# Planner slot policy (bank claims, out-of-order scratch tiles) and a reworked opening of the first feed-forward block

A Trainium2 kernel in Tile, reviewed for correctness before it was run.

## The reference

~~~python
import math
import jax, jax.numpy as jnp
from jax import lax
import numpy as np
D_MODEL = 1024
BATCH = 1
SEQ = 256
DEPTH = 2
D_MIX = D_MODEL
SSD_INNER = D_MIX // 2
SSD_HEAD_DIM = 64
SSD_HEADS = SSD_INNER // SSD_HEAD_DIM
SSD_GROUPS = 2
SSD_STATE = 128
SSD_CONV = 4
SSD_CHUNK = 128
SSD_XBC = SSD_INNER + 2 * SSD_GROUPS * SSD_STATE
POOL_WIDTH = D_MIX // 4
POOL_GROUPS = 4
POOL_GROUP_DIM = POOL_WIDTH // POOL_GROUPS
ATTN_WIDTH = D_MIX - SSD_INNER - POOL_WIDTH
ATTN_HEAD_DIM = 64
ATTN_HEADS = ATTN_WIDTH // ATTN_HEAD_DIM
ROPE_DIM = ATTN_HEAD_DIM // 4
ROPE_THETA = 500000.0
MOBA_BLOCK = 256
MOBA_TOPK = 3
MOBA_QCHUNK = 64
D_FF = 2816
RMS_EPS = 1e-6
OFF_Z = 0
OFF_XBC = OFF_Z + SSD_INNER
OFF_DT = OFF_XBC + SSD_XBC
OFF_POOL = OFF_DT + SSD_HEADS
OFF_Q = OFF_POOL + POOL_WIDTH
OFF_K = OFF_Q + ATTN_WIDTH
OFF_V = OFF_K + ATTN_WIDTH
IN_COLS = OFF_V + ATTN_WIDTH
kernel_name = "hymba_ssd_pool_moba_macaron"
def _rmsnorm(x, g):
    x32 = x.astype(jnp.float32)
    y = x32 * lax.rsqrt(jnp.mean(x32 * x32, axis=-1, keepdims=True) + RMS_EPS)
    return y.astype(x.dtype) * g
def _swiglu(h, wg, wu, wd):
    return (jax.nn.silu(h @ wg) * (h @ wu)) @ wd
def _partial_rope(t, pos):
    half = ROPE_DIM // 2
    inv_freq = ROPE_THETA ** (-jnp.arange(0, ROPE_DIM, 2, dtype=jnp.float32) / ROPE_DIM)
    ang = pos[:, None] * inv_freq[None, :]
    cos = jnp.cos(ang)[None, :, None, :]
    sin = jnp.sin(ang)[None, :, None, :]
    t32 = t[..., :ROPE_DIM].astype(jnp.float32)
    x1, x2 = t32[..., :half], t32[..., half:]
    rot = jnp.concatenate([x1 * cos - x2 * sin, x2 * cos + x1 * sin], axis=-1).astype(t.dtype)
    return jnp.concatenate([rot, t[..., ROPE_DIM:]], axis=-1)
def _ssd_chunked(xdt, dA, Bm, Cm):
    b, S, H, P = xdt.shape
    G = SSD_GROUPS
    HG = H // G
    N = Bm.shape[-1]
    L = SSD_CHUNK
    nc = S // L
    x = xdt.reshape(b, nc, L, G, HG, P)
    a = dA.reshape(b, nc, L, G, HG).transpose(0, 3, 4, 1, 2)
    Bc = Bm.reshape(b, nc, L, G, N)
    Cc = Cm.reshape(b, nc, L, G, N)
    a_cs = jnp.cumsum(a, axis=-1)
    causal = jnp.tril(jnp.ones((L, L), dtype=bool))
    seg = jnp.exp(jnp.where(causal, a_cs[..., :, None] - a_cs[..., None, :], -jnp.inf))
    cb = jnp.einsum('bclgn,bcsgn->bgcls', Cc, Bc)
    y_diag = jnp.einsum('bgcls,bghcls,bcsghp->bclghp', cb, seg, x)
    decay_in = jnp.exp(a_cs[..., -1:] - a_cs)
    states = jnp.einsum('bclgn,bghcl,bclghp->bcghpn', Bc, decay_in, x)
    chunk_decay = jnp.exp(a_cs[..., -1])
    def step(h, inp):
        st, dec = inp
        return h * dec[..., None, None] + st, h
    h0 = jnp.zeros(states.shape[:1] + states.shape[2:], states.dtype)
    _, prev = lax.scan(step, h0, (jnp.moveaxis(states, 1, 0), jnp.moveaxis(chunk_decay, -1, 0)))
    prev = jnp.moveaxis(prev, 0, 1)
    y_off = jnp.einsum('bclgn,bcghpn,bghcl->bclghp', Cc, prev, jnp.exp(a_cs))
    return (y_diag + y_off).reshape(b, S, H, P)
def _ssd_mixer(z, xbc, dt_raw, conv_w, conv_b, dt_bias, a_log, d_skip, norm_g):
    b, S, C = xbc.shape
    xbc = lax.conv_general_dilated(
        xbc, conv_w[:, None, :], window_strides=(1,), padding=[(SSD_CONV - 1, 0)],
        dimension_numbers=('NWC', 'WIO', 'NWC'), feature_group_count=C)
    xbc = jax.nn.silu(xbc + conv_b)
    gn = SSD_GROUPS * SSD_STATE
    xs = xbc[..., :SSD_INNER].reshape(b, S, SSD_HEADS, SSD_HEAD_DIM)
    Bm = xbc[..., SSD_INNER:SSD_INNER + gn].reshape(b, S, SSD_GROUPS, SSD_STATE)
    Cm = xbc[..., SSD_INNER + gn:].reshape(b, S, SSD_GROUPS, SSD_STATE)
    dt = jax.nn.softplus((dt_raw + dt_bias).astype(jnp.float32))
    A = -jnp.exp(a_log.astype(jnp.float32))
    y = _ssd_chunked(xs * dt[..., None], dt * A, Bm, Cm)
    y = y + d_skip[:, None] * xs
    y = y.reshape(b, S, SSD_INNER).astype(z.dtype)
    return _rmsnorm(y * jax.nn.silu(z), norm_g)
def _pool_mixer(u, pool_w, pool_scale):
    S = u.shape[1]
    c = jnp.cumsum(u.astype(jnp.float32), axis=1)
    t = jnp.arange(1, S + 1, dtype=jnp.float32)
    outs = []
    for g in range(POOL_GROUPS):
        w = 2 ** (g + 1)
        sl = slice(g * POOL_GROUP_DIM, (g + 1) * POOL_GROUP_DIM)
        cg = c[..., sl]
        shifted = jnp.pad(cg, ((0, 0), (w, 0), (0, 0)))[:, :S]
        mean = (cg - shifted) / jnp.minimum(t, float(w))[None, :, None]
        outs.append(jnp.einsum('bsc,cd->bsd', (mean - u[..., sl]).astype(u.dtype), pool_w[g]))
    return jnp.concatenate(outs, axis=-1) * pool_scale
def _moba_attention(q, k, v):
    b, S, H, Dh = q.shape
    q = q.transpose(0, 2, 1, 3)
    k = k.transpose(0, 2, 1, 3)
    v = v.transpose(0, 2, 1, 3)
    nb = -(-S // MOBA_BLOCK)
    sp = nb * MOBA_BLOCK
    topk = min(MOBA_TOPK, nb)
    pad = ((0, 0), (0, 0), (0, sp - S), (0, 0))
    k_pad = jnp.pad(k, pad)
    v_pad = jnp.pad(v, pad)
    kb = k_pad.reshape(b, H, nb, MOBA_BLOCK, Dh)
    vb = v_pad.reshape(b, H, nb, MOBA_BLOCK, Dh)
    k_mean = jnp.mean(kb.astype(jnp.float32), axis=3)
    gate = jnp.einsum('bhsd,bhnd->bhsn', q.astype(jnp.float32), k_mean)
    q_blk = jnp.arange(S) // MOBA_BLOCK
    past = jnp.arange(nb)[None, :] < q_blk[:, None]
    gate = jnp.where(past, gate, -jnp.inf)
    _, sel = lax.top_k(gate, topk)
    sel_valid = sel < q_blk[None, None, :, None]
    nq = S // MOBA_QCHUNK
    def chunks(t):
        return jnp.moveaxis(t.reshape((b, H, nq, MOBA_QCHUNK) + t.shape[3:]), 2, 0)
    bidx = jnp.arange(b)[:, None, None, None]
    hidx = jnp.arange(H)[None, :, None, None]
    scale = Dh ** -0.5
    def attend(args):
        qi, si, vi, ci = args
        start = ci * MOBA_QCHUNK
        q_pos = start + jnp.arange(MOBA_QCHUNK)
        kg = kb[bidx, hidx, si]
        vg = vb[bidx, hidx, si]
        s_sel = jnp.einsum('bhqd,bhqkjd->bhqkj', qi, kg).astype(jnp.float32) * scale
        s_sel = jnp.where(vi[..., None], s_sel, -jnp.inf).reshape(b, H, MOBA_QCHUNK, topk * MOBA_BLOCK)
        own = (start // MOBA_BLOCK) * MOBA_BLOCK
        ko = lax.dynamic_slice_in_dim(k_pad, own, MOBA_BLOCK, axis=2)
        vo = lax.dynamic_slice_in_dim(v_pad, own, MOBA_BLOCK, axis=2)
        s_own = jnp.einsum('bhqd,bhjd->bhqj', qi, ko).astype(jnp.float32) * scale
        k_pos = own + jnp.arange(MOBA_BLOCK)
        s_own = jnp.where(k_pos[None, :] <= q_pos[:, None], s_own, -jnp.inf)
        p = jax.nn.softmax(jnp.concatenate([s_sel, s_own], axis=-1), axis=-1).astype(v.dtype)
        p_sel = p[..., :topk * MOBA_BLOCK].reshape(b, H, MOBA_QCHUNK, topk, MOBA_BLOCK)
        return (jnp.einsum('bhqkj,bhqkjd->bhqd', p_sel, vg)
                + jnp.einsum('bhqj,bhjd->bhqd', p[..., topk * MOBA_BLOCK:], vo))
    out = lax.map(attend, (chunks(q), chunks(sel), chunks(sel_valid), jnp.arange(nq)))
    out = jnp.moveaxis(out, 0, 2).reshape(b, H, S, Dh)
    return out.transpose(0, 2, 1, 3).reshape(b, S, H * Dh)
def _hybrid_mixer(h, w_in, conv_w, conv_b, dt_bias, a_log, d_skip, ssd_norm, pool_w, pool_scale, w_out):
    b, S, _ = h.shape
    proj = h @ w_in
    z = proj[..., OFF_Z:OFF_XBC]
    xbc = proj[..., OFF_XBC:OFF_DT]
    dt_raw = proj[..., OFF_DT:OFF_POOL]
    u = proj[..., OFF_POOL:OFF_Q]
    pos = jnp.arange(S, dtype=jnp.float32)
    q = _partial_rope(proj[..., OFF_Q:OFF_K].reshape(b, S, ATTN_HEADS, ATTN_HEAD_DIM), pos)
    k = _partial_rope(proj[..., OFF_K:OFF_V].reshape(b, S, ATTN_HEADS, ATTN_HEAD_DIM), pos)
    v = proj[..., OFF_V:IN_COLS].reshape(b, S, ATTN_HEADS, ATTN_HEAD_DIM)
    y_ssd = _ssd_mixer(z, xbc, dt_raw, conv_w, conv_b, dt_bias, a_log, d_skip, ssd_norm)
    y_pool = _pool_mixer(u, pool_w, pool_scale).astype(h.dtype)
    y_attn = _moba_attention(q, k, v)
    return jnp.concatenate([y_ssd, y_pool, y_attn], axis=-1) @ w_out
def setup_inputs(seed: int = 0) -> dict:
    key = jax.random.key(seed)
    ks = jax.random.split(key, 24)
    f32 = jnp.float32
    def nrm(k, shape, fan_in):
        return jax.random.normal(k, shape, f32) * fan_in ** -0.5
    def gain(k, shape):
        return 1.0 + 0.05 * jax.random.normal(k, shape, f32)
    u_dt = jax.random.uniform(ks[9], (DEPTH, SSD_HEADS), f32)
    dt0 = jnp.exp(u_dt * (math.log(0.1) - math.log(0.001)) + math.log(0.001))
    dt_bias = dt0 + jnp.log(-jnp.expm1(-dt0))
    a_log = jnp.log(jax.random.uniform(ks[10], (DEPTH, SSD_HEADS), f32, 1.0, 16.0))
    return {
        "x": jax.random.normal(ks[0], (BATCH, SEQ, D_MODEL), f32),
        "ff1_norm_pre": gain(ks[1], (DEPTH, D_MODEL)),
        "ff1_w_gate": nrm(ks[2], (DEPTH, D_MODEL, D_FF), D_MODEL),
        "ff1_w_up": nrm(ks[3], (DEPTH, D_MODEL, D_FF), D_MODEL),
        "ff1_w_down": nrm(ks[4], (DEPTH, D_FF, D_MODEL), D_FF),
        "ff1_norm_post": gain(ks[5], (DEPTH, D_MODEL)),
        "mix_norm_pre": gain(ks[6], (DEPTH, D_MODEL)),
        "w_in": nrm(ks[7], (DEPTH, D_MODEL, IN_COLS), D_MODEL),
        "conv_w": nrm(ks[8], (DEPTH, SSD_CONV, SSD_XBC), SSD_CONV),
        "conv_b": 0.01 * jax.random.normal(ks[11], (DEPTH, SSD_XBC), f32),
        "dt_bias": dt_bias,
        "a_log": a_log,
        "d_skip": gain(ks[12], (DEPTH, SSD_HEADS)),
        "ssd_norm": gain(ks[13], (DEPTH, SSD_INNER)),
        "pool_w": nrm(ks[14], (DEPTH, POOL_GROUPS, POOL_GROUP_DIM, POOL_GROUP_DIM), POOL_GROUP_DIM),
        "pool_scale": gain(ks[15], (DEPTH, POOL_WIDTH)),
        "w_out": nrm(ks[16], (DEPTH, D_MIX, D_MODEL), D_MIX),
        "mix_norm_post": gain(ks[17], (DEPTH, D_MODEL)),
        "ff2_norm_pre": gain(ks[18], (DEPTH, D_MODEL)),
        "ff2_w_gate": nrm(ks[19], (DEPTH, D_MODEL, D_FF), D_MODEL),
        "ff2_w_up": nrm(ks[20], (DEPTH, D_MODEL, D_FF), D_MODEL),
        "ff2_w_down": nrm(ks[21], (DEPTH, D_FF, D_MODEL), D_FF),
        "ff2_norm_post": gain(ks[22], (DEPTH, D_MODEL)),
    }
def reference(x, ff1_norm_pre, ff1_w_gate, ff1_w_up, ff1_w_down, ff1_norm_post,
              mix_norm_pre, w_in, conv_w, conv_b, dt_bias, a_log, d_skip, ssd_norm,
              pool_w, pool_scale, w_out, mix_norm_post,
              ff2_norm_pre, ff2_w_gate, ff2_w_up, ff2_w_down, ff2_norm_post):
    h = x
    for l in range(DEPTH):
        f = _swiglu(_rmsnorm(h, ff1_norm_pre[l]), ff1_w_gate[l], ff1_w_up[l], ff1_w_down[l])
        h = h + 0.5 * _rmsnorm(f, ff1_norm_post[l])
        m = _hybrid_mixer(_rmsnorm(h, mix_norm_pre[l]), w_in[l], conv_w[l], conv_b[l], dt_bias[l],
                          a_log[l], d_skip[l], ssd_norm[l], pool_w[l], pool_scale[l], w_out[l])
        h = h + _rmsnorm(m, mix_norm_post[l])
        f = _swiglu(_rmsnorm(h, ff2_norm_pre[l]), ff2_w_gate[l], ff2_w_up[l], ff2_w_down[l])
        h = h + 0.5 * _rmsnorm(f, ff2_norm_post[l])
    return h
_drawn_inputs = setup_inputs
def setup_inputs(seed=0):
    import zlib
    import numpy as np
    out = dict(_drawn_inputs(seed))
    spreads = {}
    factors = {'conv_b': 4.859}
    for name, (base, spread) in spreads.items():
        noise = np.random.default_rng([zlib.crc32(name.encode()), seed]).standard_normal(out[name].shape)
        drawn = base * np.exp(spread * noise) if base else spread * noise
        out[name] = __import__('jax').numpy.asarray(drawn.astype(out[name].dtype))
    for name, factor in factors.items():
        out[name] = (out[name] * factor).astype(out[name].dtype)
    return out
~~~

## The kernel before

This version passed the check below.

Parts that the change does not touch are left out, as marked.

~~~python
import math
import re
from contextlib import ExitStack
import numpy as np
import concourse.bass as bass
import concourse.tile as tile
from concourse import mybir
from concourse._compat import with_exitstack
F32 = mybir.dt.float32
F32R = mybir.dt.float32r
BF16 = mybir.dt.bfloat16
AF = mybir.ActivationFunctionType
ALU = mybir.AluOpType
AX = mybir.AxisListType
P = 128
D = 1024
S = 256
NT = S // P
DEPTH = 2
KD = D // P
FF = 2816
NU = FF // 256
HEADS = 8
EPS = 1e-6
UNIT = 2048
QDT = 264
PEKEY = 0
PAD, MORE, LATE, SOON = 300.0, 6000.0, 2000.0, 60000.0
TMP, NBUF, ROUNDS = 14, 8, 1
RAW_BUFS = 6
PF, FINE = 2, 'g1 T1 g2'.split()
AHEAD = "".split()
ORDER = "g1 0 T1 g2 1 d u2 T2 d T3 T4".split()
SUMMED = "T3 T2".split()
SPLIT_BUFS = 5
TAIL = 4
FIRST, QUADS, PAIRS = (0, 1), (2, 4, 6, 8), (10,)
C_ID, C_U, C_SGT, C_NEG, C_CNT, C_CS = 0, 128, 256, 384, 512, 1024
C_ALL = C_CS + 2 * 32
V_CW, V_CB, V_PS, V_PW = 0, 32, 40, 42
V_ALL = V_PW + 256
R_DTB, R_AL, R_DS, R_SN = 0, 8, 16, 24
R_ALL = R_SN + 512
GRAIN, LINE, BANKS = 8, 128, ("wk", "acc")
ENGINES = ("vector", "scalar", "tensor", "gpsimd", "sync")
LAG = {("scalar", "vector"): 33.0, ("scalar", "scalar"): 123.0, ("scalar", "gpsimd"): 80.0, ("vector", "scalar"): 33.0,
       ("vector", "vector"): 84.0, ("vector", "gpsimd"): 144.0, ("gpsimd", "gpsimd"): 84.0, ("gpsimd", "vector"): 34.0, ("gpsimd", "scalar"): 34.0,
       ("tensor", "vector"): 0.0, ("tensor", "scalar"): 0.0}
class View:
    def __init__(self, tile, steps, at, rows):
        self.tile, self.steps, self.at, self.rows = tile, steps, at, rows
    def _step(self, name, args, kw, at, rows=None):
        return View(self.tile, self.steps + ((name, args, kw),), at, rows or self.rows)
    def __getitem__(self, key):
        key = key if isinstance(key, tuple) else (key,)
        a, b, _ = key[0].indices(self.rows[1] - self.rows[0])
        return self._step("__getitem__", (key,), {}, self.at[key[1:]], (self.rows[0] + a, self.rows[0] + b))
    def rearrange(self, pattern, **size):
        left, right = (re.findall(r"\([^)]*\)|\w+", x)[1:] for x in pattern.split("->"))
        names = lambda side: [n for x in side for n in x.strip("()").split()]
        assert names(left) == names(right), pattern
        for x, n in zip(left, self.at.shape):
            inner = x.strip("()").split()
            known = math.prod(size[i] for i in inner if i in size)
            for i in inner:
                size.setdefault(i, n // known)
        shape = [math.prod(size[i] for i in x.strip("()").split()) for x in right]
        kw = {k: v for k, v in size.items() if f"{k}" in pattern}
# ... lines 69 to 101 left out
class Queue:
    def __init__(self, plan, engine):
        self.plan, self.engine = plan, engine
    def __getattr__(self, name):
# ... lines 106 to 129 left out
class Planner:
    def __init__(self, slots):
        self.slots = slots
        self.ops, self.tiles, self.count = [], [], {}
        self.vector, self.scalar, self.tensor, self.gpsimd, self.sync = (Queue(self, e) for e in ENGINES)
        self.last_table, self.rush, self.hold = None, False, []
    def tile(self, shape, dtype, tag):
        return Tile(tag, shape, dtype).view()
    def add(self, engine, name, args, kw):
        o = Op()
        o.n, o.engine, o.name, o.args, o.kw = len(self.ops), engine, name, args, kw
# ... lines 141 to 181 left out
    def cost(self, o, views):
# ... lines 183 to 205 left out
        elif e == "scalar" and kind != "dma_start":
            func = o.args[2]
            o.busy = 0.844 * width + (60 if psum else 92)
            o.tail = 100.0
            if any(isinstance(v, View) for v in (o.kw.get("scale"), o.kw.get("bias"))):
                o.busy += 90
            if "accum_out" in o.kw:
                o.busy, o.tail = o.busy + 95, 150.0
            o.kind = {AF.Exp: "exp", AF.Silu: "silu"}.get(func, "any")
        elif o.name == "dma_start":
            x = next(v for _, v in views)
            size = x.cols * 4 * (x.rows[1] - x.rows[0])
            o.kind = "dma"
            o.busy, o.tail = (880.0, size / 210.0) if e == "gpsimd" else (330.0, size / 355.0)
        else:
            o.busy, o.tail = 800.0, 0.0
    def gap(self, p, o, why):
        if why == "ORDER":
            return 0.0
        if p.engine == o.engine and p.kind != "dma":
            return p.busy + p.tail + LAG[p.engine, p.engine] if why == "RAW" and p.engine != "tensor" else 0.0
        if p.kind == "dma":
            return p.tail + (MORE if p.engine == "gpsimd" else 2500.0)
        return p.busy + p.tail + LAG.get((p.engine, o.engine), 55.0)
    def arrange(self, target=None):
        ops = self.ops
        post = [[] for _ in ops]
        for o in ops:
            for p, why in o.pre.items():
                post[p.n].append((o, self.gap(p, o, why) + (PAD if p.engine != "tensor" else 0)))
        if target is None:
            at, target = 0.0, {}
            for o in ops:
                if o.engine == "tensor":
                    target[o.n] = at
                    at += o.busy
        end = max(target.values()) + 10000.0
        for o in reversed(ops):
            o.late = -1e9 if o.rush else min([target.get(o.n, end)] + [q.late - g for q, g in post[o.n]])
        missing = [len(o.pre) for o in ops]
        ready = [0.0] * len(ops)
        hand = {e: [o for o in ops if o.engine == e and not o.pre] for e in ENGINES}
        free = dict.fromkeys(ENGINES, 0.0)
        loads, idle, table = Loads(), 0.0, "any"
        turn = dict.fromkeys(self.slots, 0)
        places = {k: [(0.0, i) for i in range(n)] for k, n in self.slots.items()}
        for t in self.tiles:
            t.left, t.end, t.slot = t.uses, 0.0, None
        order = []
        def earliest(o):
            s = max(free[o.engine], ready[o.n])
            if o.kind == "dma" and not o.rush:
                s = max(s, o.late + idle - SOON)
            seen = {}
            for t in o.tiles:
                if t.slot is not None:
                    continue
                k = seen.get(t.tag, 0)
                seen[t.tag] = k + 1
                if turn[t.tag] + k != t.index or len(places[t.tag]) <= k:
                    return None
                s = max(s, sorted(places[t.tag])[k][0])
            return s
        def pick(e):
            best = [(s, o) for o in hand[e] if (s := earliest(o)) is not None]
            if not best:
                return None
            first = min(s for s, _ in best)
            now = [(o.n if e == "tensor" and PEKEY else o.late, o.n, s, o) for s, o in best if s <= first + 20]
            late, _, s, o = min(now)
            if e != "tensor":
                for sx, x in best:
                    if sx > first + 20 and sx < s + o.busy and x.late < o.late:
                        if max(0.0, s + o.busy - x.late - idle) > max(0.0, sx + x.busy - late - idle):
                            late, s, o = x.late, sx, x
            return s, o
        choice = {}
        dirty = set(ENGINES)
        while len(order) < len(ops):
            for e in ENGINES:
                choice[e] = pick(e)
            s, e = min((c[0], e) for e, c in choice.items() if c)
            o = choice[e][1]
            hand[e].remove(o)
            for t in o.tiles:
                if t.slot is None:
                    places[t.tag].sort()
                    t.slot = places[t.tag].pop(0)[1]
                    turn[t.tag] += 1
            o.start = s
            busy = o.busy
            if o.kind in ("exp", "silu"):
                busy += 1300.0 * (table not in ("any", o.kind))
                table = o.kind
            if o.kind == "dma":
                done = loads.add(1, s + 2800, o.tail) + LATE if e == "gpsimd" else loads.add(0, s + 1500, o.tail) + 1500
            else:
                done = s + busy + o.tail
            if e == "tensor":
                idle += s - free[e]
            free[e] = s + busy
            order.append(o)
            for q, g in post[o.n]:
                why = q.pre[o]
                r = done + LAG.get((e, q.engine), 55.0)
                if why == "ORDER":
                    r = s
                elif q.engine == e and o.kind != "dma":
                    r = done + LAG[e, e] if why == "RAW" and e != "tensor" else s
                ready[q.n] = max(ready[q.n], r)
                missing[q.n] -= 1
                if not missing[q.n]:
                    hand[q.engine].append(q)
            for t in o.tiles:
                t.left -= 1
                t.end = max(t.end, done)
                if not t.left:
                    places[t.tag].append((t.end + 55.0, t.slot))
        self.order, self.total = order, max(free.values())
        return {o.n: o.start for o in ops if o.engine == "tensor"}
    def emit(self, nc, sbuf, tiny, psum):
        put = lambda x: x.place() if isinstance(x, View) else x
        for o in self.order:
            for t in o.tiles:
                if t.real is None:
                    n, size = math.prod(t.shape[1:]), mybir.dt.size(t.dtype)
                    small = n * size < 4 * LINE
                    pool = psum if t.tag in BANKS else tiny if small else sbuf
                    pad = 0 if small else -n % (LINE // size)
                    x = pool.tile([t.shape[0], n + pad], t.dtype, tag=t.tag, name=f"{t.tag}{t.index}", bufs=self.slots[t.tag])
                    x = x[:, :n]
                    if len(t.shape) == 3:
                        x = x.rearrange("p (a b) -> p a b", a=t.shape[1])
                    t.real = x
            getattr(getattr(nc, o.engine), o.name)(*map(put, o.args), **{k: put(v) for k, v in o.kw.items()})
class Weights:
    def __init__(self, nc):
        self.nc, self.units, self.raw, self.jobs, self.parts = nc, [], {}, [], {}
        self.loaded = self.split = 0
    def unit(self, src, cols=UNIT, add=()):
        self.units.append((src, cols, add))
        return len(self.units) - 1
    def job(self, unit, sum_of=None, free=(), pieces=1, add=()):
        self.jobs.append((unit, sum_of, free, pieces, add))
        return len(self.jobs) - 1
    def plan(self, src, cols=UNIT, pieces=1):
        u = self.unit(src, cols)
        return self.job(u, free=(u,), pieces=pieces)
    def load(self):
        i = self.loaded
        src, cols, add = self.units[i]
        t = self.nc.tile([P, KD * QDT], F32, "raw")
# ... lines 358 to 363 left out
        self.loaded += 1
    def get(self, i):
        while i >= self.split:
            u, sum_of = self.jobs[self.split][:2]
# ... lines 368 to 371 left out
    def split_next(self):
# ... lines 373 to 375 left out
        hi, lo = self.parts[i] = [nc.tile([P, KD * QDT], F32R, x) for x in ("hi", "lo")]
        step = cols // pieces
        for c in range(0, cols, step):
            s = slice(c, c + step)
            if sum_of:
                x, op, y = sum_of
                nc.vector.tensor_tensor(raw[:, s], self.raw[x][:, s], self.raw[y][:, s], op=op)
            nc.scalar.activation(hi[:, s], raw[:, s], AF.Copy)
            nc.vector.tensor_tensor(lo[:, s], raw[:, s], hi[:, s].bitcast(F32), op=ALU.subtract)
        for v, src in add:
            nc.gpsimd.dma_start(self.raw[v][:, :cols], src, accum_op=ALU.add)
        for v in free:
            del self.raw[v]
        self.split += 1
    def done(self, i):
        del self.parts[i]
@with_exitstack
def hybrid_trunk_kernel(ctx: ExitStack, tc: tile.TileContext, a, out: bass.AP):
    slots = dict(raw=RAW_BUFS, hi=SPLIT_BUFS, lo=SPLIT_BUFS, t=TMP, n=NBUF, wk=4, acc=4)
    nc = Planner(slots)
    def keep(shape, dtype, name):
        slots[name] = 1
        return nc.tile(shape, dtype, name)
    def buf(dtype=F32, n=512, tag="t"):
        return nc.tile([P, n], dtype, tag)
    def tiny(n):
        slots[f"s{n}"] = 2 if n > 64 else 12
        return nc.tile([P, n], F32, f"s{n}")
    def bank(tag="wk"):
        return nc.tile([P, 512], F32, tag)
    def banks2():
        return [bank("acc"), bank("acc")]
    W = Weights(nc)
    h = keep([P, NT, D], F32, "h")
    nc.rush = True
    for i in range(2):
        nc.sync.dma_start(h[:, 0, i * 512 : (i + 1) * 512], a["x"][:P, i * 512 : (i + 1) * 512])
    grow = buf(tag="n")
    for i in range(2):
        nc.scalar.dma_start(grow[64 * i : 64 * i + 1], a["gains"][0, 0:1, i * 512 : (i + 1) * 512])
    nc.rush = False
    cst = keep([P, C_ALL], F32, "cst")
    ident = keep([P, P], F32, "ident")
    nc.gpsimd.memset(ident, 1.0)
    nc.gpsimd.affine_select(ident, ident, pattern=[[-1, P]], compare_op=ALU.is_equal, fill=0.0, base=0, channel_multiplier=1)
    upper = cst[:, C_U : C_U + P]
    after = cst[:, C_SGT : C_SGT + P]
    cnt = cst[:, C_CNT : C_CNT + 512]
    halfexp = keep([P, 1], F32, "halfexp")
    nc.gpsimd.memset(halfexp, -0.5)
    after_r = keep([P, P], F32R, "after_r")
    ident_b, neg_b = (keep([P, P], BF16, f"b{i}") for i in range(2))
    zeros = buf(BF16, 512, "n")
    nc.vector.memset(zeros, 0.0)
    ones = buf(n=P, tag="n")
    nc.vector.memset(ones, 1.0)
    warm = bank()
    for _ in range(6):
        nc.tensor.matmul(warm, zeros[:, :P], zeros, start=True, stop=True)
    def more_constants():
        nc.sync.dma_start(cst, a["consts"])
        nc.scalar.activation(after_r, after, AF.Copy)
        nc.scalar.activation(ident_b, cst[:, C_ID : C_ID + P], AF.Copy)
        nc.scalar.activation(neg_b, cst[:, C_NEG : C_NEG + P], AF.Copy)
    gains = keep([P, 2, D], F32, "gains")
    xT = [keep([P, KD, S], F32R, f"xT{i}") for i in range(2)]
    def load_gain(which, l, n):
        row = a["gains"][l, n : n + 1, :]
        nc.sync.dma_start(gains[:, which, :], row.to_broadcast([P, D]))
    def split_into(dst, at, src_f32):
        hi, lo = dst[0][at], dst[1][at]
        nc.scalar.activation(hi, src_f32, AF.Copy)
        nc.vector.tensor_tensor(lo, src_f32, hi.bitcast(F32), op=ALU.subtract)
    def rsqrt_sum(ssq, eps):
        v, r = tiny(1), tiny(1)
        nc.vector.tensor_scalar(v, ssq[0], eps, None, op0=ALU.add)
        for s in ssq[1:]:
            w = tiny(1)
            nc.scalar.activation(w, s, AF.Identity, bias=v)
            v = w
        nc.gpsimd.tensor_tensor(r, v, halfexp, op=ALU.pow)
        return r
    def square_sum(x, n, gain=1.0):
        junk, ssq = buf(BF16, 512, "n"), tiny(1)
        nc.scalar.activation(junk, x, AF.Square, scale=1.0 / (gain * math.sqrt(n)), accum_out=ssq)
        return ssq
    def post(t, f, gain, store=None):
        fg = [buf(tag="n"), buf(tag="n")]
        def scaled(i):
            nc.vector.tensor_tensor(fg[i], f[i], gains[:, 1, i * 512 : (i + 1) * 512], op=ALU.mult)
        ssq = [square_sum(f[0], D, gain)]
        scaled(0)
        ssq.append(square_sum(f[1], D, gain))
        r = rsqrt_sum(ssq, EPS / (gain * gain))
        scaled(1)
        for i in range(2):
            s = slice(i * 512, (i + 1) * 512)
            nc.vector.scalar_tensor_tensor(h[:, t, s], fg[i], r, h[:, t, s], op0=ALU.mult, op1=ALU.add)
            if store:
                store(t, s)
    def pre_scale(t, gain=None):
        r = rsqrt_sum([square_sum(h[:, t, i * 512 : (i + 1) * 512], D) for i in range(2)], EPS)
        xn = [buf(tag="n"), buf(tag="n")]
        for i in range(2):
            s = slice(i * 512, (i + 1) * 512)
            nc.vector.scalar_tensor_tensor(xn[i], h[:, t, s], r, gain[i] if gain else gains[:, 0, s], op0=ALU.mult, op1=ALU.mult)
        return xn
    def pre_turn(t, xn, left=None, late=False):
        turned = []
        for i in range(2):
            ps = bank()
            for k in range(4):
                nc.tensor.transpose(ps[:, k * P : (k + 1) * P], xn[i][:, k * P : (k + 1) * P], ident)
            at = (slice(None), slice(4 * i, 4 * i + 4), slice(t * P, (t + 1) * P))
            split_into(xT, at, ps.rearrange("p (k n) -> p k n", k=4))
            turned.append(ps)
        def keep():
            for i in range(2):
                left[i] = buf()
                nc.scalar.activation(left[i], turned[i], AF.Copy)
        if left is None:
            return
        if t == 0:
            return keep if late else keep()
        def part(name, x):
            left[name] = (buf(F32R, tag="n"), buf(F32R, tag="n"))
            split_into(left[name], (slice(None), slice(None)), x)
            left[name] = [y.rearrange("p (k n) -> p k n", k=4) for y in left[name]]
        s1, s3 = buf(), buf()
        x11, x12 = left.pop(0), left.pop(1)
        nc.scalar.activation(s1, turned[1], AF.Copy)
        nc.vector.tensor_tensor(s1, turned[0], s1, op=ALU.subtract)
        part("S1", s1)
        nc.vector.tensor_tensor(s3, x11, turned[0], op=ALU.subtract)
        nc.vector.tensor_tensor(x11, s1, x11, op=ALU.subtract)
        part("S2", x11)
        part("S3", s3)
        nc.vector.tensor_tensor(x12, x12, x11, op=ALU.add)
        part("S4", x12)
        for i, (name, k, t_) in enumerate((("X11", 0, 0), ("X12", 4, 0), ("X22", 4, 1))):
            left[name] = [x[:, k : k + 4, t_ * P : (t_ + 1) * P] for x in xT]
    def mm_feat(ps, u, c, x=xT, ncols=256):
        hi, lo = (w[:, : KD * ncols].rearrange("p (k n) -> p k n", k=KD) for w in W.get(u))
        s = slice(c, c + P)
        for i, (w, y) in enumerate(((hi, x[0]), (hi, x[1]), (lo, x[0]))):
            for k in range(KD):
                nc.tensor.matmul(ps, w[:, k, s], y[:, k, :], start=i == 0 and k == 0, stop=i == 2 and k == KD - 1)
    def mm_tok(ps, u, t, ncols=256):
        hi, lo = (w[:, : KD * ncols].rearrange("p (k n) -> p k n", k=KD) for w in W.get(u))
        s = slice(t * P, (t + 1) * P)
        for i, (x, w) in enumerate(((xT[0], hi), (xT[0], lo), (xT[1], hi))):
            for k in range(KD):
                nc.tensor.matmul(ps, x[:, k, s], w[:, k, :], start=i == 0 and k == 0, stop=i == 2 and k == KD - 1)
    def mm_half(ps, us, t, pin=False):
        for h, u in enumerate(us):
            hi, lo = (w[:, :UNIT].rearrange("p (k n) -> p k n", k=4) for w in W.get(u))
            x = [y[:, 4 * h : 4 * h + 4, t * P : (t + 1) * P] for y in xT]
            parts = [(k, i) for i in range(3) for k in range(4)]
            for n, (k, i) in enumerate(parts):
                y, w = ((x[0], hi), (x[0], lo), (x[1], hi))[i]
                nc.tensor.matmul(ps, y[:, k, :], w[:, k, :], start=h == 0 and n == 0,
                                     stop=h == 1 and n == len(parts) - 1)
            if t == NT - 1:
                W.done(u)
    def mm_rows(acc, u, t, xs, first, last):
        hi, lo = (w[:, :UNIT].rearrange("p (j n) -> p j n", j=2) for w in W.get(u))
        s = slice(t * P, (t + 1) * P)
        xh, xl = (x.rearrange("p (j n) -> p j n", j=2) for x in xs)
        parts = [(j, i, b) for i in range(3) for j in range(2) for b in range(2)]
        if last:
            parts.sort(key=lambda p: p[2])
        for j, i, b in parts:
            x, w = ((xh, hi), (xh, lo), (xl, hi))[i]
            nc.tensor.matmul(acc[b], x[:, j, s], w[:, j, b * 512 : (b + 1) * 512],
                             start=first and j == 0 and i == 0, stop=last and j == 1 and i == 2)
    def plan_ffn(l, n):
        p = {}
        def down(i):
            p["d", i] = W.plan(a[f"ff{n}_d"][l, i])
        def pair(i):
            for k in "gu":
                p[k, i] = W.plan(a[f"ff{n}_{k}"][l, PAIRS.index(i)])
        def block(i, src, before):
            names = "g1 u1 g2 u2".split()
            S_ = dict(zip(names, (src[k] for k in range(4))))
            chain, sums, base = {"T1": "u1", "T2": "u2", "T4": "g2"}, {"T1": ("g1",), "T2": ("T1",), "T4": ("T2",)}, {}
            steps = [s for s in ORDER if s not in "01"]
            u, left = {}, list(before)
            def unit(k, key=None, add=()):
                key = key or k
                if key not in u:
                    u[key] = W.unit(S_[k], add=add)
                return u[key]
            jobs = []
            uses = {}
            for s in steps:
                if s == "d":
                    jobs.append((s, None, None, None))
                    continue
                if s == "g1":
                    k, y = "g1", None
# ... lines 577 to 595 left out
            for n, (s, k, y, z) in enumerate(jobs):
# ... lines 597 to 600 left out
                for x in (k, y):
                    if x:
                        if "+" in x:
                            v, w = x.split("+")
                            unit(v, x, add=(S_[w],))
                        else:
                            unit(x)
                free = tuple(u[x] for x in (k, y) if x and uses[x] == n)
                add = []
                if s in order[:3]:
                    t = order[order.index(s) + 1]
                    if t in SUMMED and not (t == "T1" and "T1" in AHEAD):
                        add.append((u[k], S_[chain[t]]))
                if s == "T1" and "T3" in SUMMED:
                    add.append((u["u1"], S_["u2"]))
                p[s, i] = W.job(u[k], (u[k], ALU.add, u[y]) if y else None, free=free, add=add, pieces=PF if i == QUADS[0] and s in FINE else 1)
            assert not left
        for i in range(2):
            for k in range(2):
                p["f", i, k] = W.plan(a[f"ff{n}_f"][l, 2 * i + k], pieces=4)
        before = list(FIRST)
        for i in range(2, NU):
# ... lines 623 to 627 left out
            elif i in QUADS:
                block(i, a[f"ff{n}_q"][l, QUADS.index(i)], before)
                before = [i, i + 1]
        for b in before:
            down(b)
        return p
    def gate(pg, pu):
        s = buf()
        nc.scalar.activation(s, pg, AF.Silu)
        hf = buf()
        nc.vector.tensor_tensor(hf, pu, s, op=ALU.mult)
        return hf
    def ffn_first(t, p, pin=False):
        ps = [bank(), bank()]
        for i in range(2):
            mm_half(ps[i], [p["f", i, k] for k in range(2)], t, pin)
        hf = gate(*ps)
        return hf
    def turn_h(t, hf, hT):
        ps = bank()
        for k in range(4):
            nc.tensor.transpose(ps[:, k * P : (k + 1) * P], hf[:, k * P : (k + 1) * P], ident)
        ps = ps.rearrange("p (k n) -> p k n", k=4)
        for i in range(2):
            dst = [x.rearrange("p (j n) -> p j n", j=2) for x in hT[i]]
            split_into(dst, (slice(None), slice(None), slice(t * P, (t + 1) * P)), ps[:, 2 * i : 2 * i + 2, :])
    def ffn_pair(i, p, turn):
        pg, pu = bank(), bank()
        for ps, k in ((pg, "g"), (pu, "u")):
            for j in range(2):
                mm_feat(ps[:, j * 256 : (j + 1) * 256], p[k, i], j * P)
            W.done(p[k, i])
            turn(1 if k == "g" else 0)
        hf = gate(pg, pu)
        hT = (buf(F32R), buf(F32R))
        split_into(hT, (slice(None), slice(None)), hf)
        return hT
    def product(ps, left, job, first):
        hi, lo = (w[:, :UNIT].rearrange("p (k n) -> p k n", k=4) for w in W.get(job))
        parts = [(k, i) for i in range(3) for k in range(4)]
        for n, (k, i) in enumerate(parts):
            x, w = ((left[0], hi), (left[0], lo), (left[1], hi))[i]
            nc.tensor.matmul(ps, x[:, k, :], w[:, k, :], start=first and n == 0, stop=n == len(parts) - 1,
                             skip_group_check=not first)
        W.done(job)
    def ffn_quad(i, p, left, turn, downs):
        downs = list(downs)
        pa = pb = pc = pd = h0 = h1 = done = None
        for s in ORDER:
            if s in "01":
                turn(int(s))
            elif s == "d":
                if downs:
                    downs.pop(0)()
            elif s == "g1":
                pa = bank()
                product(pa, left["X11"], p[s, i], True)
            elif s == "T1":
                pc = bank()
                product(pc, left["S1"], p[s, i], True)
                h1 = buf()
                nc.scalar.activation(h1, pc, AF.Copy)
            elif s == "T2":
                product(pb, left["S2"], p[s, i], False)
                pd = bank()
                nc.scalar.activation(pd, pb, AF.Copy)
                w2 = buf()
                nc.scalar.activation(w2, pb, AF.Copy)
                nc.vector.tensor_tensor(pc, pc, w2, op=ALU.subtract)
                if done:
                    nc.vector.tensor_tensor(h0, pc, h0, op=ALU.mult)
            elif s == "T3":
                product(pd, left["S3"], p[s, i], False)
                nc.vector.tensor_tensor(h1, h1, pd, op=ALU.subtract)
            elif s == "g2":
                pb = bank()
                nc.scalar.activation(pb, pa, AF.Copy)
                product(pa, left["X12"], p[s, i], False)
                h0 = buf()
                nc.scalar.activation(h0, pa, AF.Silu)
            elif s == "T4":
                product(pd, left["X22"], p[s, i], False)
                nc.scalar.activation(w2, pd, AF.Silu)
                nc.vector.tensor_tensor(h1, h1, w2, op=ALU.mult)
            elif s == "u2":
                product(pc, left["S4"], p[s, i], False)
                done = True
                if pd is not None:
                    nc.vector.tensor_tensor(h0, pc, h0, op=ALU.mult)
        assert not downs
        return [h0, h1]
    def ffn(l, n, p, gain, turned, left, next_left, before_next, last, later=None):
        acc = [None, None]
        hT = {}
        hf = [ffn_first(0, p, pin=later is not None)]
        turned()
        hf.append(ffn_first(1, p))
        def down(i, t):
            if acc[t] is None:
                acc[t] = banks2()
            mm_rows(acc[t], p["d", i], t, hT[i], i == 0, i == NU - 1)
        def both(i):
            down(i, 0)
            if i < NU - TAIL:
                down(i, 1)
                W.done(p["d", i])
        before = list(FIRST)
        for i in range(2, NU):
            if i not in QUADS + PAIRS:
                continue
            if hf:
                for b in before:
                    hT[b] = (buf(F32R), buf(F32R))
            def turn(t):
                if hf:
                    turn_h(t, hf[t], [hT[b] for b in before])
            if i in PAIRS:
                hT[i] = ffn_pair(i, p, turn)
                for b in before:
                    both(b)
                hf, before = None, [i]
            else:
                hf = ffn_quad(i, p, left, turn, [lambda b=b: both(b) for b in before])
                before = [i, i + 1]
            if later:
                later()
                later = None
        for b in before:
            both(b)
        post(0, acc[0], gain, before_next if last else None)
        xn0 = None if last else before_next(0)
        for i in range(NU - TAIL, NU):
            if i == NU - 1 and not last:
# ... lines 761 to 780 left out
    def mixer(l, p, turned, next_left, before_next):
# ... lines 782 to 785 left out
        qk, v, dtr = [], [], keep([P, NT, HEADS], F32, "dtr")
        def first(t):
            pq, pkv = bank(), bank()
            last = t == NT - 1
# ... lines 790 to 929 left out
        for g in range(2):
            B_, C_ = conv["B"][:, g * 256 : (g + 1) * 256], conv["C"][:, g * 256 : (g + 1) * 256]
# ... lines 932 to 966 left out
        def pool_means():
# ... lines 968 to 987 left out
            return d
        def rows_out(ps, scale=None):
            dst = (buf(F32R), buf(F32R))
            if scale is None:
# ... lines 992 to 1068 left out
        carry()
        pp = bank("acc")
        pw = vec[:, V_PW : V_PW + 256].rearrange("p (j n) -> p j n", j=2)
        for j in range(2):
            nc.tensor.matmul(pp[:, j * 256 : (j + 1) * 256], pw[:, j, :], d[:, j, :], start=True, stop=True)
        y_pool = rows_out(pp, vec[:, V_PS : V_PS + 2])
        y1 = scan(1)
        yn1 = gated(1, y1, sz1)
        acc = [banks2(), banks2()]
        mm_rows(acc[0], p["wa"], 0, y_attn, True, False)
        gated_turn(0, yn0)
        mm_rows(acc[0], p["wp"], 0, y_pool, False, False)
        mm_rows(acc[0], p["ws0"], 0, y_ssd[0], False, False)
        mm_rows(acc[0], p["ws1"], 0, y_ssd[1], False, True)
        gated_turn(1, yn1)
        post(0, acc[0], 1.0)
        xn0 = before_next(0)
        mm_rows(acc[1], p["wa"], 1, y_attn, True, False)
        W.done(p["wa"])
        mm_rows(acc[1], p["wp"], 1, y_pool, False, False)
        W.done(p["wp"])
        mm_rows(acc[1], p["ws0"], 1, y_ssd[0], False, False)
        W.done(p["ws0"])
        pre_turn(0, xn0, left=next_left)
        mm_rows(acc[1], p["ws1"], 1, y_ssd[1], False, True)
        W.done(p["ws1"])
        post(1, acc[1], 1.0)
        xn1 = before_next(1)
        return lambda: pre_turn(1, xn1, left=next_left)
    plans = []
    for l in range(DEPTH):
        plans.append((plan_ffn(l, 1), plan_mix(l), plan_ffn(l, 2)))
    nc.sync.dma_start(h[:, 1, :], a["x"][P:, :])
    gain = banks2()
    for i in range(2):
        r = slice(64 * i, 64 * i + 1)
        nc.tensor.matmul(gain[i], ones[r], grow[r], start=True, stop=True)
    nc.rush = True
    xn0 = pre_scale(0, gain)
    nc.rush = False
    left = {}
    pre_turn(0, xn0, left=left)
    xn1 = pre_scale(1, gain)
    turned = lambda: pre_turn(1, xn1, left=left)
    def later():
        more_constants()
        load_gain(1, 0, 1)
        load_gain(0, 0, 2)
    for l in range(DEPTH):
        def step(n):
            def f(t):
                r = pre_scale(t)
                if t == 1:
                    load_gain(1, l + n // 3, 2 * (n % 3) + 1)
                    if 3 * l + n + 1 < 3 * DEPTH:
                        load_gain(0, l + (n + 1) // 3, 2 * ((n + 1) % 3))
                return r
            return f
        def store(t, s):
            nc.sync.dma_start(out[t * P : (t + 1) * P, s], h[:, t, s])
        f1, mx, f2 = plans[l]
        end = l == DEPTH - 1
        turned = ffn(l, 1, f1, 0.5, turned, left, None, step(1), False, None if l else later)
        left = {}
        turned = mixer(l, mx, turned, left, step(2))
        left, now = None if end else {}, left
        turned = ffn(l, 2, f2, 0.5, turned, now, left, store if end else step(3), end)
    best, target = None, None
    for _ in range(ROUNDS):
        target = nc.arrange(target)
        if best is None or nc.total < best[0]:
            best = nc.total, nc.order
    nc.order = best[1]
    sbuf = ctx.enter_context(tc.tile_pool(name="sbuf", bufs=1))
    small = ctx.enter_context(tc.tile_pool(name="small", bufs=1))
    psum = ctx.enter_context(tc.tile_pool(name="psum", bufs=1, space=bass.MemoryType.PSUM))
# ... lines 1145 to 1212 left out
def kernel(**inputs):
# ... lines 1214 to 1218 left out
    for name, x in _layout(inputs).items():
        x = np.ascontiguousarray(x)
        arrays[f"in_{name}"] = x
        aps[name] = nc.dram_tensor(f"in_{name}", x.shape, mybir.dt.from_np(x.dtype), kind="ExternalInput").ap()
    out = nc.dram_tensor("out_0", (S, D), F32, kind="ExternalOutput").ap()
# ... lines 1224 to 1228 left out
~~~

## The change

The change shortens the start of the kernel and gives the list scheduler more freedom. Users of a `wk` PSUM bank now inherit urgency from the tile that will want the bank four places later, and `t` and `n` scratch tiles may be placed ahead of their turn when enough slots remain for those they overtake. At the start, both token tiles of x are loaded first, their transposes move to the `acc` banks, and the first feed-forward unit interleaves both token tiles over each weight job. The Strassen-like sums of the left operand are postponed until after the gates.

~~~diff
--- before.py
+++ after.py
@@ -26,8 +26,10 @@
 QDT = 264
 PEKEY = 0
 PAD, MORE, LATE, SOON = 300.0, 6000.0, 2000.0, 60000.0
 TMP, NBUF, ROUNDS = 14, 8, 1
+CLAIM = "wk".split()
+SKIP = "t n".split()
 RAW_BUFS = 6
 PF, FINE = 2, 'g1 T1 g2'.split()
 AHEAD = "".split()
 ORDER = "g1 0 T1 g2 1 d u2 T2 d T3 T4".split()
@@ -239,16 +241,30 @@
                 if o.engine == "tensor":
                     target[o.n] = at
                     at += o.busy
         end = max(target.values()) + 10000.0
+        users, line = {}, {}
+        for o in ops:
+            for t in o.tiles:
+                if t not in users:
+                    users[t] = []
+                    line.setdefault(t.tag, []).append(t)
+                users[t].append(o)
+        for tag, tiles in line.items():
+            if tag in CLAIM:
+                for old, new in zip(tiles, tiles[self.slots[tag]:]):
+                    first = users[new][0]
+                    for o in users[old]:
+                        if o.n < first.n:
+                            post[o.n].append((first, self.gap(o, first, "WAR") + (PAD if o.engine != "tensor" else 0)))
         for o in reversed(ops):
             o.late = -1e9 if o.rush else min([target.get(o.n, end)] + [q.late - g for q, g in post[o.n]])
         missing = [len(o.pre) for o in ops]
         ready = [0.0] * len(ops)
         hand = {e: [o for o in ops if o.engine == e and not o.pre] for e in ENGINES}
         free = dict.fromkeys(ENGINES, 0.0)
         loads, idle, table = Loads(), 0.0, "any"
-        turn = dict.fromkeys(self.slots, 0)
+        turn, taken = dict.fromkeys(self.slots, 0), {k: set() for k in self.slots}
         places = {k: [(0.0, i) for i in range(n)] for k, n in self.slots.items()}
         for t in self.tiles:
             t.left, t.end, t.slot = t.uses, 0.0, None
         order = []
@@ -261,9 +277,10 @@
                 if t.slot is not None:
                     continue
                 k = seen.get(t.tag, 0)
                 seen[t.tag] = k + 1
-                if turn[t.tag] + k != t.index or len(places[t.tag]) <= k:
+                ahead = t.index - turn[t.tag] - sum(turn[t.tag] < i < t.index for i in taken[t.tag])
+                if len(places[t.tag]) <= max(k, ahead) or ahead > k and t.tag not in SKIP:
                     return None
                 s = max(s, sorted(places[t.tag])[k][0])
             return s
         def pick(e):
@@ -290,9 +307,12 @@
             for t in o.tiles:
                 if t.slot is None:
                     places[t.tag].sort()
                     t.slot = places[t.tag].pop(0)[1]
-                    turn[t.tag] += 1
+                    taken[t.tag].add(t.index)
+                    while turn[t.tag] in taken[t.tag]:
+                        taken[t.tag].remove(turn[t.tag])
+                        turn[t.tag] += 1
             o.start = s
             busy = o.busy
             if o.kind in ("exp", "silu"):
                 busy += 1300.0 * (table not in ("any", o.kind))
@@ -305,9 +325,11 @@
                 idle += s - free[e]
             free[e] = s + busy
             order.append(o)
             for q, g in post[o.n]:
-                why = q.pre[o]
+                why = q.pre.get(o)
+                if why is None:
+                    continue
                 r = done + LAG.get((e, q.engine), 55.0)
                 if why == "ORDER":
                     r = s
                 elif q.engine == e and o.kind != "dma":
@@ -407,10 +429,12 @@
         return [bank("acc"), bank("acc")]
     W = Weights(nc)
     h = keep([P, NT, D], F32, "h")
     nc.rush = True
-    for i in range(2):
-        nc.sync.dma_start(h[:, 0, i * 512 : (i + 1) * 512], a["x"][:P, i * 512 : (i + 1) * 512])
+    for t in range(NT):
+        for i in range(2):
+            s = slice(i * 512, (i + 1) * 512)
+            nc.sync.dma_start(h[:, t, s], a["x"][t * P : (t + 1) * P, s])
     grow = buf(tag="n")
     for i in range(2):
         nc.scalar.dma_start(grow[64 * i : 64 * i + 1], a["gains"][0, 0:1, i * 512 : (i + 1) * 512])
     nc.rush = False
@@ -422,8 +446,10 @@
     after = cst[:, C_SGT : C_SGT + P]
     cnt = cst[:, C_CNT : C_CNT + 512]
     halfexp = keep([P, 1], F32, "halfexp")
     nc.gpsimd.memset(halfexp, -0.5)
+    eps = keep([P, 1], F32, "eps")
+    nc.gpsimd.memset(eps, EPS)
     after_r = keep([P, P], F32R, "after_r")
     ident_b, neg_b = (keep([P, P], BF16, f"b{i}") for i in range(2))
     zeros = buf(BF16, 512, "n")
     nc.vector.memset(zeros, 0.0)
@@ -441,11 +467,14 @@
     xT = [keep([P, KD, S], F32R, f"xT{i}") for i in range(2)]
     def load_gain(which, l, n):
         row = a["gains"][l, n : n + 1, :]
         nc.sync.dma_start(gains[:, which, :], row.to_broadcast([P, D]))
-    def split_into(dst, at, src_f32):
+    def split_into(dst, at, src_f32, vector=False):
         hi, lo = dst[0][at], dst[1][at]
-        nc.scalar.activation(hi, src_f32, AF.Copy)
+        if vector:
+            nc.vector.tensor_copy(hi, src_f32)
+        else:
+            nc.scalar.activation(hi, src_f32, AF.Copy)
         nc.vector.tensor_tensor(lo, src_f32, hi.bitcast(F32), op=ALU.subtract)
     def rsqrt_sum(ssq, eps):
         v, r = tiny(1), tiny(1)
         nc.vector.tensor_scalar(v, ssq[0], eps, None, op0=ALU.add)
@@ -473,22 +502,28 @@
             nc.vector.scalar_tensor_tensor(h[:, t, s], fg[i], r, h[:, t, s], op0=ALU.mult, op1=ALU.add)
             if store:
                 store(t, s)
     def pre_scale(t, gain=None):
-        r = rsqrt_sum([square_sum(h[:, t, i * 512 : (i + 1) * 512], D) for i in range(2)], EPS)
+        if gain and t:
+            junk, ssq, v, r = buf(BF16, D, "n"), tiny(1), tiny(1), tiny(1)
+            nc.scalar.activation(junk, h[:, t, :], AF.Square, scale=1.0 / math.sqrt(D), accum_out=ssq)
+            nc.scalar.activation(v, ssq, AF.Identity, bias=eps)
+            nc.gpsimd.tensor_tensor(r, v, halfexp, op=ALU.pow)
+        else:
+            r = rsqrt_sum([square_sum(h[:, t, i * 512 : (i + 1) * 512], D) for i in range(2)], EPS)
         xn = [buf(tag="n"), buf(tag="n")]
         for i in range(2):
             s = slice(i * 512, (i + 1) * 512)
             nc.vector.scalar_tensor_tensor(xn[i], h[:, t, s], r, gain[i] if gain else gains[:, 0, s], op0=ALU.mult, op1=ALU.mult)
         return xn
-    def pre_turn(t, xn, left=None, late=False):
+    def pre_turn(t, xn, left=None, late=False, tag="wk", first=False):
         turned = []
         for i in range(2):
-            ps = bank()
+            ps = bank(tag)
             for k in range(4):
                 nc.tensor.transpose(ps[:, k * P : (k + 1) * P], xn[i][:, k * P : (k + 1) * P], ident)
             at = (slice(None), slice(4 * i, 4 * i + 4), slice(t * P, (t + 1) * P))
-            split_into(xT, at, ps.rearrange("p (k n) -> p k n", k=4))
+            split_into(xT, at, ps.rearrange("p (k n) -> p k n", k=4), first and i == 0)
             turned.append(ps)
         def keep():
             for i in range(2):
                 left[i] = buf()
@@ -500,21 +535,23 @@
         def part(name, x):
             left[name] = (buf(F32R, tag="n"), buf(F32R, tag="n"))
             split_into(left[name], (slice(None), slice(None)), x)
             left[name] = [y.rearrange("p (k n) -> p k n", k=4) for y in left[name]]
-        s1, s3 = buf(), buf()
-        x11, x12 = left.pop(0), left.pop(1)
-        nc.scalar.activation(s1, turned[1], AF.Copy)
-        nc.vector.tensor_tensor(s1, turned[0], s1, op=ALU.subtract)
-        part("S1", s1)
-        nc.vector.tensor_tensor(s3, x11, turned[0], op=ALU.subtract)
-        nc.vector.tensor_tensor(x11, s1, x11, op=ALU.subtract)
-        part("S2", x11)
-        part("S3", s3)
-        nc.vector.tensor_tensor(x12, x12, x11, op=ALU.add)
-        part("S4", x12)
-        for i, (name, k, t_) in enumerate((("X11", 0, 0), ("X12", 4, 0), ("X22", 4, 1))):
-            left[name] = [x[:, k : k + 4, t_ * P : (t_ + 1) * P] for x in xT]
+        def sums():
+            s1, s3 = buf(), buf()
+            x11, x12 = left.pop(0), left.pop(1)
+            nc.scalar.activation(s1, turned[1], AF.Copy)
+            nc.vector.tensor_tensor(s1, turned[0], s1, op=ALU.subtract)
+            part("S1", s1)
+            nc.vector.tensor_tensor(s3, x11, turned[0], op=ALU.subtract)
+            nc.vector.tensor_tensor(x11, s1, x11, op=ALU.subtract)
+            part("S2", x11)
+            part("S3", s3)
+            nc.vector.tensor_tensor(x12, x12, x11, op=ALU.add)
+            part("S4", x12)
+            for i, (name, k, t_) in enumerate((("X11", 0, 0), ("X12", 4, 0), ("X22", 4, 1))):
+                left[name] = [x[:, k : k + 4, t_ * P : (t_ + 1) * P] for x in xT]
+        return sums if late else sums()
     def mm_feat(ps, u, c, x=xT, ncols=256):
         hi, lo = (w[:, : KD * ncols].rearrange("p (k n) -> p k n", k=KD) for w in W.get(u))
         s = slice(c, c + P)
         for i, (w, y) in enumerate(((hi, x[0]), (hi, x[1]), (lo, x[0]))):
@@ -525,19 +562,21 @@
         s = slice(t * P, (t + 1) * P)
         for i, (x, w) in enumerate(((xT[0], hi), (xT[0], lo), (xT[1], hi))):
             for k in range(KD):
                 nc.tensor.matmul(ps, x[:, k, s], w[:, k, :], start=i == 0 and k == 0, stop=i == 2 and k == KD - 1)
-    def mm_half(ps, us, t, pin=False):
+    def mm_quarter(ps, u, h, t, order=(0, 1, 2), last=True):
+        hi, lo = (w[:, :UNIT].rearrange("p (k n) -> p k n", k=4) for w in W.get(u))
+        x = [y[:, 4 * h : 4 * h + 4, t * P : (t + 1) * P] for y in xT]
+        parts = [(k, i) for i in order for k in range(4)]
+        for n, (k, i) in enumerate(parts):
+            y, w = ((x[0], hi), (x[0], lo), (x[1], hi))[i]
+            nc.tensor.matmul(ps, y[:, k, :], w[:, k, :], start=h == 0 and n == 0 and i == 0,
+                             stop=h == 1 and n == len(parts) - 1 and last)
+        if t == NT - 1 and last:
+            W.done(u)
+    def mm_half(ps, us, t):
         for h, u in enumerate(us):
-            hi, lo = (w[:, :UNIT].rearrange("p (k n) -> p k n", k=4) for w in W.get(u))
-            x = [y[:, 4 * h : 4 * h + 4, t * P : (t + 1) * P] for y in xT]
-            parts = [(k, i) for i in range(3) for k in range(4)]
-            for n, (k, i) in enumerate(parts):
-                y, w = ((x[0], hi), (x[0], lo), (x[1], hi))[i]
-                nc.tensor.matmul(ps, y[:, k, :], w[:, k, :], start=h == 0 and n == 0,
-                                     stop=h == 1 and n == len(parts) - 1)
-            if t == NT - 1:
-                W.done(u)
+            mm_quarter(ps, u, h, t)
     def mm_rows(acc, u, t, xs, first, last):
         hi, lo = (w[:, :UNIT].rearrange("p (j n) -> p j n", j=2) for w in W.get(u))
         s = slice(t * P, (t + 1) * P)
         xh, xl = (x.rearrange("p (j n) -> p j n", j=2) for x in xs)
@@ -636,13 +675,28 @@
         nc.scalar.activation(s, pg, AF.Silu)
         hf = buf()
         nc.vector.tensor_tensor(hf, pu, s, op=ALU.mult)
         return hf
-    def ffn_first(t, p, pin=False):
+    def ffn_first(t, p):
         ps = [bank(), bank()]
         for i in range(2):
-            mm_half(ps[i], [p["f", i, k] for k in range(2)], t, pin)
+            mm_half(ps[i], [p["f", i, k] for k in range(2)], t)
         hf = gate(*ps)
+        return hf
+    def ffn_both(p, turned):
+        ps = [[], []]
+        for i in range(2):
+            for t in range(NT):
+                ps[t].append(bank())
+            for k in range(2):
+                for order in ((0, 2), (1,)):
+                    for t in range(NT):
+                        mm_quarter(ps[t][i], p["f", i, k], k, t, order, order == (1,))
+                        if turned:
+                            sums = turned()
+                            turned = None
+        hf = [gate(*ps[t]) for t in range(NT)]
+        sums()
         return hf
     def turn_h(t, hf, hT):
         ps = bank()
         for k in range(4):
@@ -718,11 +772,14 @@
         return [h0, h1]
     def ffn(l, n, p, gain, turned, left, next_left, before_next, last, later=None):
         acc = [None, None]
         hT = {}
-        hf = [ffn_first(0, p, pin=later is not None)]
-        turned()
-        hf.append(ffn_first(1, p))
+        if later:
+            hf = ffn_both(p, turned)
+        else:
+            hf = [ffn_first(0, p)]
+            turned()
+            hf.append(ffn_first(1, p))
         def down(i, t):
             if acc[t] is None:
                 acc[t] = banks2()
             mm_rows(acc[t], p["d", i], t, hT[i], i == 0, i == NU - 1)
@@ -1097,20 +1154,19 @@
         return lambda: pre_turn(1, xn1, left=next_left)
     plans = []
     for l in range(DEPTH):
         plans.append((plan_ffn(l, 1), plan_mix(l), plan_ffn(l, 2)))
-    nc.sync.dma_start(h[:, 1, :], a["x"][P:, :])
     gain = banks2()
     for i in range(2):
         r = slice(64 * i, 64 * i + 1)
         nc.tensor.matmul(gain[i], ones[r], grow[r], start=True, stop=True)
     nc.rush = True
     xn0 = pre_scale(0, gain)
     nc.rush = False
     left = {}
-    pre_turn(0, xn0, left=left)
+    pre_turn(0, xn0, left=left, tag="acc", first=True)
     xn1 = pre_scale(1, gain)
-    turned = lambda: pre_turn(1, xn1, left=left)
+    turned = lambda: pre_turn(1, xn1, left=left, late=True, tag="acc")
     def later():
         more_constants()
         load_gain(1, 0, 1)
         load_gain(0, 0, 2)
~~~

## The check

The check is the build for the chip, then a run in the instruction-level simulator with its race detector on. The run must end, and the outputs must be finite and agree with the reference within bounds. The ways it can end:

A. it passes
B. a data race: two accesses to the same memory (SBUF, PSUM or DRAM) that nothing orders, a PSUM bank conflict among them
C. a semaphore race: a wait that different increments can meet, or an increment or clear that is not ordered with a wait and can change what the wait sees
D. deadlock or hang: instructions wait on each other for ever, whether the build finds the cycle, the simulator stops, or the run times out
E. NaN or inf turns up in an output or on the way
F. wrong values: finite, but they differ from the reference by more than the check allows
G. a read of memory that was never written or still holds another tile's data, or an access out of bounds
H. the build refuses the kernel: no space, an operand or instruction that the hardware rules do not allow, or a check of the builder such as low-precision accumulation
I. the chip stops the program with an error

## The review, before the run

**Slot order in the planner (deadlock).** `ahead` counts untaken tiles of lower index. A `t` or `n` tile may jump only if `len(places)` exceeds `max(k, ahead)`, so at least `ahead` slots stay free. Take the highest tile taken so far: every lower untaken tile still has a slot. The earliest unscheduled op therefore always finds room, provided program order fits. For other tags, `ahead > k` gives the old in-order rule. Emission calls `pool.tile` in planner order, and a slot returns only after the last use is ordered, so Tile sees a feasible serial order.

**Program order fits.**
- `wk`: `warm` is dead before `ffn_both` takes its four banks, exactly four slots.
- `acc`: `gain` takes two and `pre_turn(0)` takes two. `gain` dies in `pre_scale(1, gain)`, then `pre_turn(1)` takes two. The first `banks2()` of `down` can use tile 0's pair, and the second follows `sums()`.
- `n`: S1 to S4 in hi and lo fill exactly eight slots, as before. `xn1` dies at its transposes.

**Claim edges.** They are added only for `o.n < first.n`, so the reversed `late` pass sees a computed `q.late`. In the scheduling loop, `q.pre.get(o)` skips pure claims. If `o` is also a true predecessor of `first`, `post[o.n]` holds the pair twice and `missing` drops twice, which could release `first` one dependency early. This place deserves the least trust.

It needs an op that uses a bank exactly four tiles back and directly feeds the first op on the new bank. A quad takes pa, turn0, pc, pb, turn1, pd as 0 to 5, and the next quad takes 6 to 11.
- Turn0' (7) claims against pb (3), but h0's last writer reads pc (2).
- Turn1' (10) claims against pa' (6), but h1's last writer uses no `wk` bank directly.
- pb' and pd' begin with copies whose predecessor is a matmul on another bank.
- After `ffn_first`, pa claims against tile 1's transpose bank, but X11 reads tile 0 columns.
- In `ffn_both` the banks are 1 to 4 and turn0 is 6. It claims against 2, while hf0 comes from 3.

No collision appears there. The mixer is only partly shown. A duplicate there also needs another predecessor not yet ordered when `first` starts.

**`ffn_both` and `mm_quarter`.** Orders `(0, 2)` and `(1,)` cover all three hi/lo products. `start` is true once per bank (h 0, n 0, i 0), and `stop` once, at h 1 with `last`. `W.done` runs after tile 1's final part, and jobs are fetched in planned order. `turned()` is recorded after tile 0's first quarter and before tile 1 reads `xT`. `sums()` runs before any quad reads `left`.

**Written bits.** `product(pb, ...)` and `product(pd, ...)` accumulate onto ScalarE-written banks, so the bits must already be set. The Trainium skill's "PSUM — Partial Sum Buffer" says ScalarE writes do not change them and a first matmul clears a whole bank. In the new opening all four `wk` banks carry complete 512-column groups. pb should inherit the second gate's bank, which frees before turn0's bank. pd should follow pa. A transpose bank ahead of pb or pd would be dangerous, but the expected order avoids it.

**`pre_scale(1, gain)`.** One 1024-column square with scale 1/sqrt(D) gives the mean, and `bias=eps` adds EPS. The BF16 junk is 2048 bytes, the existing `n` slot size. `eps` is memset before use.

**`split_into(..., vector=True)`.** VectorE already writes F32R in `lo`. The copy should round on output, and `lo` subtracts what was stored. If it did not round, only half of one token tile would lose precision.

**Space and inputs.** `eps` adds one tiny tile, and SBUF is tight. All four x pieces are loaded once, and the old tile 1 load is removed.

Chances: A 0.77, B 0.01, C 0.01, D 0.04, E 0.02, F 0.06, G 0.05, H 0.03, I 0.01.

Forecast: A.

## The result

The version gave wrong values.

~~~text
output 0 (1, 256, 1024): relative error 5.450e-01 (under 2e-2 is asked for); farthest at (0, 208, 638): 0.08848831057548523 for -7.477590560913086
~~~

## The repair

A later version passed the same check. Against the failing version:

~~~diff
--- before.py
+++ after.py
@@ -22,19 +22,19 @@
 NU = FF // 256
 HEADS = 8
 EPS = 1e-6
 UNIT = 2048
 QDT = 264
 PEKEY = 0
 PAD, MORE, LATE, SOON = 300.0, 6000.0, 2000.0, 60000.0
 TMP, NBUF, ROUNDS = 14, 8, 1
 CLAIM = "wk".split()
-SKIP = "t n".split()
+SKIP = "".split()
 RAW_BUFS = 6
 PF, FINE = 2, 'g1 T1 g2'.split()
 AHEAD = "".split()
 ORDER = "g1 0 T1 g2 1 d u2 T2 d T3 T4".split()
 SUMMED = "T3 T2".split()
 SPLIT_BUFS = 5
 TAIL = 4
 FIRST, QUADS, PAIRS = (0, 1), (2, 4, 6, 8), (10,)
 C_ID, C_U, C_SGT, C_NEG, C_CNT, C_CS = 0, 128, 256, 384, 512, 1024
~~~

## Why

The only difference between the failing and the passing version is `SKIP = "t n".split()` against an empty list. Letting `t` and `n` tiles be placed ahead of their turn is therefore needed for the wrong values. How that changes numbers is not printed; what follows is the explanation that the code supports best.

`ffn_quad` accumulates onto PSUM banks that ScalarE has just written: `nc.scalar.activation(pb, pa, AF.Copy)` before `product(pb, left["S2"], p[s, i], False)`, and `nc.scalar.activation(pd, pb, AF.Copy)` before the T3 and T4 products. With `first` False no matmul has `start` set, and `skip_group_check=not first` is passed. The Trainium skill's page "PSUM — Partial Sum Buffer" says that ScalarE writes leave the written-bits alone, and that a matmul without the first flag adds only where the bit is set and otherwise overwrites. So `pb` and `pd` are right only if their bank's previous user left all 512 columns set.

Complete 512-column groups do that. `turn_h` and `pre_turn` write four transposes of 128 columns into one bank. If each carries the first flag, each clears the whole bank's bits, and only columns 384 to 511 stay set. A seed copied into such a bank loses columns 0 to 383 at the next product. No dependency is violated and nothing is NaN; the sums are simply finite and wrong.

Number the `wk` tiles of one quad in code order: `pa` 0, turn(0) 1, `pc` 2, `pb` 3, turn(1) 4, `pd` 5. With `pc` and `pb` live, two of the four banks remain. `pd` is safe when turn(1) takes turn(0)'s bank and `pd` takes `pa`'s, that is, when turn(0)'s bank frees before `pa`'s.

Strict `t` order pushes that way. `pa` is last read by `nc.scalar.activation(h0, pa, AF.Silu)`, the first write of `h0`. turn(0)'s last read is the first write of its fourth `hT` tile, which comes before `h0` in code. With `SKIP`, `h0` may be placed first, so turn(1) can get `pa`'s bank and `pd` turn(0)'s.

`pb` is exposed too. In `ffn_both`, the product `hf` of tile 1 is first written by the last read of its `pu` bank, and strict order places it before turn(0)'s `hT` tiles. In later feed-forward blocks, `s1` and `s3` are first written by the last reads of the two `pre_turn` banks, ahead of the second gate's tiles. `SKIP` drops all three orders. `earliest` and the slot choice never look at what a bank last held, and `emit` does not pass the planner's slot to `pool.tile`, so the real bank is Tile's choice.

An element near zero against -7.48, with a relative error of 0.545, fits lost partial sums. Token 208 lies in tile 1, the half that `pd` feeds, but one element proves little.

With `SKIP` empty, `ahead > k and t.tag not in SKIP` refuses every overtaking, which restores the old rule. The repair leaves `CLAIM`, `ffn_both`, `mm_quarter`, the late sums, the `acc` transposes and `eps` in place, so none of them alone makes this check fail. On this reading the repair restores a favourable order but does not remove the reliance on bank history. A direct cure would seed `pb` and `pd` through the tensor engine, from an SBUF copy, with `start=True`, or keep transposes and other part-bank groups, such as the 256-column ones of `ffn_pair`, out of the banks that they use (not run).

The evidence does not settle which quad went wrong, which bank each tile received, or which flags `transpose` sets. A second candidate is the duplicate entry in `post`, which lowers `missing` twice when a claim edge doubles a real one. The claim edges remain in the passing version, yet a different schedule could hide that fault. No such pair turns up in the shown feed-forward code; the mixer is largely left out.

## On a chip

If the explanation holds, the chip would be wrong as well: the skill's PSUM page reports that a matmul without the first flag overwrites where the bit is clear, with wrong numbers and no error. Which columns suffer would depend on the flags of the transposes, which are not shown.

## The review in hindsight

The review came to the likely mechanism and then closed it on an expectation: "A transpose bank ahead of pb or pd would be dangerous, but the expected order avoids it." It also wrote "pb should inherit the second gate's bank, which frees before turn0's bank. pd should follow pa." It never asked which line enforces that order.

The nearest to such a line is the in-order test in `earliest`, and the change relaxes it for `t` and `n`. The first write of `hf`, `h0` or the fourth `hT` tile is also the last read of a `wk` bank, so the order of `t` tiles steers the order in which banks free. The review judged `SKIP` only for deadlock, where its slot count agrees with a run that ended. It applied the written-bit question to "the new opening" and named no later block, although `SKIP` acts on every quad and the later blocks still put `pre_turn` in `wk`.

The suspicion of `missing` dropping twice was reasonable, but it took the title of least trusted place and F got only 0.06.

## What to carry to other kernels

When a matmul without the first flag accumulates onto a bank that ScalarE or VectorE seeded with anything but zero, its result depends on what the bank's earlier matmuls and transposes left in the written-bits, and no data dependency records that. After any change to a scheduler or to slot policy, even for SBUF tiles alone, list the possible previous users of each such bank and find the line that forces the safe one. If only an expected order does so, treat it as open, or seed through the tensor engine with the first flag set, after checking that no other accumulation group is open in that bank.
